# A change to a kernel

A Trainium2 kernel in raw Bass. Each change is traced through the code before it is run; then its result is given, and at the end why.

## The inputs

From the reference program:

~~~python
D_MODEL = 1024
BATCH = 1
SEQ = 512
DEPTH = 1
CHUNK = 64
N_HEADS = 8
HEAD_DIM = 64
D_ATTN = N_HEADS * HEAD_DIM
LEFT_CHUNKS = 8
BAND = (LEFT_CHUNKS + 1) * CHUNK
REL_CLIP = 128
N_REL = 2 * REL_CLIP + 1
D_CONV = D_MODEL // 2
CONV_W = 31
N_BRANCH = 2
D_IN = 2 * D_CONV + 3 * D_ATTN + N_BRANCH * D_MODEL
PEER_HEADS = 8
PEER_NKEYS = 128
PEER_N = PEER_NKEYS * PEER_NKEYS
PEER_DQ = 256
PEER_DH = PEER_DQ // 2
PEER_TOPK = 16
PEER_BLOCK = 128
EPS = 1e-6
NEG_INF = -1e30
kernel_name = 'hybrid_conv_chunkattn_peer_adaln'
_drawn_inputs = setup_inputs
def setup_inputs(seed: int = 0) -> dict:
    key = jax.random.key(seed)
    ks = jax.random.split(key, 24)
    f32 = jnp.float32
    def nrm(k, shape, scale):
        return jax.random.normal(k, shape, f32) * scale
    L, D = DEPTH, D_MODEL
    return {
        'x': nrm(ks[0], (BATCH, SEQ, D), 1.0),
        'c': nrm(ks[1], (BATCH, D), 1.0),
        'w_ada': nrm(ks[2], (L, D, 6 * D), 0.5 * D ** -0.5),
        'b_ada': nrm(ks[3], (L, 6 * D), 0.02),
        'norm1_g': 1.0 + nrm(ks[4], (L, D), 0.1),
        'norm2_g': 1.0 + nrm(ks[5], (L, D), 0.1),
        'w_in': nrm(ks[6], (L, D, D_IN), D ** -0.5),
        'conv_dw': nrm(ks[7], (L, CONV_W, D_CONV), CONV_W ** -0.5),
        'conv_b': nrm(ks[8], (L, D_CONV), 0.02),
        'conv_ln_g': 1.0 + nrm(ks[9], (L, D_CONV), 0.1),
        'conv_ln_b': nrm(ks[10], (L, D_CONV), 0.02),
        'w_conv_out': nrm(ks[11], (L, D_CONV, D), D_CONV ** -0.5),
        'q_norm_g': 1.0 + nrm(ks[12], (L, HEAD_DIM), 0.1),
        'k_norm_g': 1.0 + nrm(ks[13], (L, HEAD_DIM), 0.1),
        'rel_bias': nrm(ks[14], (L, N_HEADS, N_REL), 0.5),
        'w_attn_out': nrm(ks[15], (L, D_ATTN, D), D_ATTN ** -0.5),
        'w_out': nrm(ks[16], (L, D, D), D ** -0.5),
        'peer_wq': nrm(ks[17], (L, D, PEER_HEADS * PEER_DQ), D ** -0.5),
        'peer_keys': nrm(ks[18], (L, PEER_HEADS, 2, PEER_NKEYS, PEER_DH), PEER_DH ** -0.5),
        'peer_u': nrm(ks[19], (L, PEER_N, D), D ** -0.5),
        'peer_v': nrm(ks[20], (L, PEER_N, D), PEER_HEADS ** -0.5),
    }
def setup_inputs(seed=0):
    import zlib
    import numpy as np
    out = dict(_drawn_inputs(seed))
    spreads = {}
    factors = {'b_ada': 4.096,
     'norm1_g': 4.14,
     'norm2_g': 2.697,
     'conv_b': 8.0,
     'conv_ln_g': 4.216,
     'conv_ln_b': 23.077,
     'q_norm_g': 8.0,
     'k_norm_g': 8.0,
     'rel_bias': 4.995}
    for name, (base, spread) in spreads.items():
        noise = np.random.default_rng([zlib.crc32(name.encode()), seed]).standard_normal(out[name].shape)
        drawn = base * np.exp(spread * noise) if base else spread * noise
        out[name] = __import__('jax').numpy.asarray(drawn.astype(out[name].dtype))
    for name, factor in factors.items():
        out[name] = (out[name] * factor).astype(out[name].dtype)
    return out
~~~

## The kernel

This version passes the check below. Parts that the changes do not touch are left out, as marked.

~~~python
from contextlib import ExitStack
import numpy as np
import concourse.bass as bass
from concourse import mybir
ACT = mybir.ActivationFunctionType
ALU = mybir.AluOpType
AX = mybir.AxisListType
F32 = mybir.dt.float32
F32R = mybir.dt.float32r
U32 = mybir.dt.uint32
P = 128
T = 512
D = 1024
DC = D // P
TT = T // P
EPS = 1e-6
HEADS = 8
HD = 64
CHUNK = 64
TAPS = 31
CC = 4
PH = 8
TOPK = 16
NKEY = 128
LOWEST = -3.0e38
MASKED = -1e30
RING = 4
# ... lines 28 to 34 stand in the diff
GLU0, QK0, V0, MIX0 = 0, 8, 16, 20
MIX = []
for _m in range(DC):
    MIX += [("gate", _m, 0), ("gate", _m, 1)]
    if _m == 1:
# ... lines 40 to 42 left out
WOUT0 = MIX0 + len(MIX)
WQ0 = WOUT0 + DC
FRONT = WQ0 + 2 * PH
SLABS = NKEY
VBASE = FRONT + SLABS
UNITS = VBASE + SLABS
TB = 32
SC = 5
LAG = 3
ND = T - P
DT = ND // P
GT = DT
# ... lines 55 to 67 left out
DOTS_A = EARLY_DOTS + G_TURNS * G_DOTS
LATE_TURNS = (SLABS - 4 - G_LAST) // 4
assert DOTS_A + 4 * (LATE_TURNS + 1) == PICKS
ACT_HOTS = (1, 3, 4, 6, 7)
C_RING = 8
# ... lines 73 to 79 stand in the diff
            return ctx.enter_context(nc.sbuf_tensor("sb_" + name, shape, dt))
        def sem(name):
            return ctx.enter_context(nc.semaphore(name))
        w_hi = sb("w_hi", [P, RING, 1024], F32R)
        w_lo = sb("w_lo", [P, RING, 1024], F32R)
        act_hi = sb("act_hi", [P, DC, T], F32R)
        act_lo = sb("act_lo", [P, DC, T], F32R)
        mix_hi = sb("mix_hi", [P, DC, T], F32R)
        mix_lo = sb("mix_lo", [P, DC, T], F32R)
        stage = sb("stage", [P, RING, 1024])
        x = sb("x", [P, DC, T])
        wide = sb("wide", [P, DC, T])
        par = sb("par", [P, PAR_COLS])
        const = sb("const", [P, 6 * P])
        htok = sb("htok", [P, D])
        selt = htok[0:16, :]
        mod = sb("mod", [P, ADA])
        small = sb("small", [P, 160])
        scr = sb("scr", [P, 13952])
        ident = const[:, 0:P]
        ones = const[:, P:2 * P]
# ... lines 101 to 104 left out
        def col(name, i=0, n=1):
            return par[:, COL[name][0] + i:COL[name][0] + i + n]
        def at(off, shape):
            n = int(np.prod(shape))
            v = scr[:, off:off + n]
            if len(shape) == 2:
                return v.rearrange("p (a b) -> p a b", b=shape[1])
            if len(shape) == 3:
                return v.rearrange("p (a b c) -> p a b c", b=shape[1], c=shape[2])
            return v
        vtok = at(0, [TT, 512])
        y = at(2048, [CC, T])
        U_W = TAPS - 1 + T
        u = at(4096, [CC, U_W])
        toep = at(6272, [2, T])
        r1 = 7296
        ada = at(r1, [4, 1024])
        ada2 = at(0, [2, 1024])
        cond2 = at(6272, [1024])
        pt = at(r1, [2, TT, T])
# ... lines 125 to 131 stand in the diff
        keys = at(8192, [2 * PH, NKEY])
        qf = at(10240, [2, T])
        IJW = 3
        wf = wide[:, :, :].rearrange("p a b -> p (a b)")
        def wat(off, n):
# ... lines 137 to 155 left out
        atile = at(8 * ND, [2, 4, ND])
        cf = at(8192, [2, ND])
        fin = at(9216, [2, T])
        rows = x[:, :, :].rearrange("p (s a) t -> p s (a t)", s=4)
        acc = at(10240, [1024])
        idx3 = at(13184, [2, P]).bitcast(U32)
        w3 = at(13440, [P])
        dots = at(13568, [P])
        g3 = at(13696, [P])
        dot4 = at(13824, [4])
        idxc = at(13840, [4]).bitcast(U32)
        bank = [ctx.enter_context(nc.psum_tensor(f"bank{b}", [P, 512], F32)) for b in range(8)]
# ... lines 168 to 174 stand in the diff
        ada_in = [sem(f"ada_in{i}") for i in range(4)]
        ada2_in = [sem(f"ada2_in{i}") for i in range(2)]
        cond_in = sem("cond_in")
        w_in = [sem(f"w_in{i}") for i in range(RING)]
        toep_in = [sem(f"toep_in{i}") for i in range(2)]
# ... lines 180 to 183 left out
        gw_out = [sem(f"gw_out{i}") for i in range(2)]
        out_in = [sem(f"out_in{i}") for i in range(2)]
        w_round = sem("w_round")
        w_split = sem("w_split")
        w_used = sem("w_used")
# ... lines 189 to 196 stand in the diff
        ms_ok = sem("ms_ok")
        rt_ok = sem("rt_ok")
        a_pre = sem("a_pre")
        a_hi = sem("a_hi")
        a_lo = sem("a_lo")
# ... lines 202 to 241 left out
        ht_ok = sem("ht_ok")
# ... lines 243 to 256 left out
        def sums_read(n):
# ... lines 258 to 263 left out
            if n < WOUT0:
                kind = MIX[n - MIX0]
                return (m_ok, kind[1] + 1) if kind[0] == "out" else (sig_ok, CC + 2 * kind[1] + kind[2] + 1)
            return (x2_ok, n - WOUT0 + 1) if n < WQ0 else (qf_ok, n - WQ0 + 1)
        block = ctx.enter_context(nc.Block())
        @block.sync
        def _(sp):
            for i in range(2):
                half = slice(i * DC // 2, (i + 1) * DC // 2)
                sp.dma_start(x[:, half, :], x_d[half].rearrange("c p t -> p c t")).then_inc(x_in[i], 16)
            def load(n, slot, src):
                if not isinstance(n, int) or n >= RING:
                    sp.wait_ge(w_split, n - RING + 1)
                return sp.dma_start(stage[:, slot, :], src.rearrange("a p n -> p (a n)"))
# ... lines 278 to 284 stand in the diff
            for n in range(2, RING):
                load(n, n, w_front[n:n + 1]).then_inc(w_in[n], 16)
            with sp.Fori(1, FRONT // RING) as turn:
                for slot in range(RING):
                    load(turn * RING + slot, slot, w_front[bass.ds(turn * RING + slot, 1)]).then_inc(w_in[slot], 16)
            with sp.Fori(0, SLABS // RING) as turn:
                for slot in range(RING):
                    load(turn * RING + (FRONT + slot), slot, u_d[bass.ds(turn * RING + slot, 1)]).then_inc(w_in[slot], 16)
            def slab_load(k, s, first=False):
                if not first:
                    sp.wait_ge(c_mul, k * 4 - 4)
                for i in range(2):
                    sp.wait_ge(a_out[i], k * 32 + 32)
# ... lines 298 to 302 left out
            for s in range(2):
                sp.wait_ge(gw_out[s], 16 * G_TURNS)
            slab_load(0, 0, True)
            def v_loads(half, s):
                for slot in range(RING):
                    load(half * RING + (VBASE + slot), slot, v_d[bass.ds(half * RING + slot, 1)]).then_inc(w_in[slot], 16)
# ... lines 309 to 312 left out
            with sp.Fori(0, SLABS // RING // 2 - 1) as tt2:
# ... lines 314 to 316 left out
            sp.dma_start(wide[:, :, :], x2_d.rearrange("c p t -> p c t")).then_inc(x2_in, 16)
            for m in range(DC):
                sp.wait_ge(fin_ok, m + 1)
                sp.dma_start(out_d[m], fin[:, m % 2, :]).then_inc(out_in[m % 2], 16)
            for i in range(2):
                sp.wait_ge(out_in[i], 16 * DC // 2)
# ... lines 323 to 328 stand in the diff
                pool.dma_start(toep[:, h % 2, :], toep_d[:, h, :]).then_inc(toep_in[h % 2], 16)
                pool.wait_ge(toep_in[h % 2], 16 * (h // 2 + 1))
                nc.gpsimd.memset(toep[0:CHUNK, h % 2, T - CHUNK:T], MASKED).then_inc(msk_ok, 1)
            pool.wait_ge(o_ok, HEADS)
# ... lines 333 to 339 stand in the diff
                pool.wait_ge(w_round, n + 1)
                if isinstance(n, int):
                    pool.wait_ge(w_split, n)
                else:
                    pool.nop(nofuse=True)
                nc.gpsimd.tensor_tensor(w_lo[:, slot, :], stage[:, slot, :], w_hi[:, slot, :].bitcast(F32),
                                        ALU.subtract).then_inc(w_split, 1)
            for n in range(POOL_FIRST, WQ0 + 4):
                split_unit(n, n % RING)
            pool.wait_ge(a_pre, 2 * DC)
            pool.dma_start(x2_d.rearrange("c p t -> p c t"), x[:, :, :]).then_inc(x2_out, 16)
# ... lines 351 to 391 left out
        def round_unit(act, n, slot):
            act.wait_ge(w_in[slot], 16 * (n // RING + 1) if isinstance(n, int) else n[1])
            nn = n if isinstance(n, int) else n[0]
            if not isinstance(n, int) or n >= RING:
                act.wait_ge(w_used, nn - RING + 1)
            nc.scalar.activation(w_hi[:, slot, :], stage[:, slot, :], ACT.Copy).then_inc(w_round, 1)
        @block.scalar
        def _(act):
# ... lines 400 to 407 stand in the diff
                if used > 0:
                    act.wait_ge(sq_used, used)
                nc.scalar.activation(sq[:, squares % 2, :], src, ACT.Square).then_inc(sq_ok, 1)
                squares += 1
            for m in range(DC):
                if m % (DC // 2) == 0:
# ... lines 414 to 430 stand in the diff
                norm_chunk(m, 0, small[:, 8 + m:9 + m], mod[:, m:m + 1])
            round_unit(act, 2, 2)
            def evac(n):
                pb = UB[n % 4][:, :]
                act.wait_ge(w_used, n + 1)
# ... lines 436 to 441 left out
                elif n < V0:
                    nc.scalar.activation(wide[:, n - QK0, :], pb, ACT.Copy).then_inc(qk_ok, 1)
# ... lines 444 to 448 left out
            act.wait_ge(ms_ok, 2)
            nc.scalar.activation(rstd[0:16, :], rstd[0:16, :], ACT.Sqrt).then_inc(rt_ok, 1)
            for tt in range(TT):
# ... lines 452 to 455 left out
                nc.scalar.activation(vtok[:, tt, :], UB[tt][:, :], ACT.Copy).then_inc(v_ok, 1)
            for n in range(MIX0, MIX0 + 3):
                round_unit(act, n, n % RING)
            for s in range(HEADS * TT + LAG + 1):
                if s < HEADS * TT:
                    n = (s % TT + 1) * P
                    act.wait_ge(sb_ok, s + 1)
                    nc.scalar.activation(sc[:, s % SC, 0:n], sc[:, s % SC, 0:n], ACT.Exp,
                                         bias=small[:, 120 + s % 8:121 + s % 8],
                                         accum_out=small[:, 128 + s % 8:129 + s % 8]).then_inc(e_ok, 1)
                r = s - 1
                if 0 <= r < HEADS * TT:
                    n = (r % TT + 1) * P
                    act.wait_ge(ri_ok, r + 1)
                    nc.scalar.activation(sc[:, r % SC, 0:n], sc[:, r % SC, 0:n], ACT.Copy,
                                         scale=small[:, 136 + r % 8:137 + r % 8]).then_inc(p_ok, 1)
                r = s - LAG
                if 0 <= r < HEADS * TT:
# ... lines 474 to 478 left out
                    nc.scalar.activation(pt[:, h % 2, 0:q + 1, q * P:(q + 1) * P],
                                         UB[r % 2][:, 0:n].rearrange("p (b q) -> p b q", q=P),
                                         ACT.Copy).then_inc(pt_ok, 1)
                if r in (2 * TT, 4 * TT, 6 * TT):
                    pair = r // (2 * TT) - 1
                    act.wait_ge(o_ok, 2 * pair + 2)
                    nc.scalar.activation(mix_hi[:, CC + pair, :], UB[2 + pair % 2][:, :], ACT.Copy).then_inc(a_hi, 1)
                    hi += 1
            act.wait_ge(o_ok, HEADS)
# ... lines 488 to 494 stand in the diff
                if kind[0] == "gate":
                    _, m, br = kind
                    act.wait_ge(w_used, n + 1)
                    if m >= 2:
                        act.wait_ge(m_ok, m - 1)
                    nc.scalar.activation(gate[:, 2 * (m % 2) + br, :], UB[n % 4][:, :], ACT.Sigmoid).then_inc(sig_ok, 1)
            for n in range(MIX0, WOUT0):
# ... lines 502 to 504 left out
                if n == MIX0 + 1:
# ... lines 506 to 508 left out
                    act.wait_ge(ms_ok, 4)
                    nc.scalar.activation(rstd, rstd, ACT.Sqrt).then_inc(rt_ok, 1)
                if n == MIX0 + 3:
                    for i in range(CC):
                        act.wait_ge(y_nrm, i + 1)
                        nc.scalar.activation(y[:, i, :], y[:, i, :], ACT.Silu, scale=col("ln_g", i),
                                             bias=col("ln_b", i)).then_inc(y_act, 1)
                        act.wait_ge(y_act, i + 1)
                        nc.scalar.activation(mix_hi[:, i, :], y[:, i, :], ACT.Copy).then_inc(a_hi, 1)
                        hi += 1
            def merged_round(m):
                nonlocal hi
                if m == 0:
                    act.wait_ge(w_used, WOUT0 - 1)
                act.wait_ge(m_ok, m + 1)
                nc.scalar.activation(act_hi[:, m, :], wide[:, m, :], ACT.Copy).then_inc(a_hi, 1)
# ... lines 525 to 527 left out
            for n in range(WOUT0, WQ0):
                m = n - WOUT0 - 1
                if m >= 0:
                    act.wait_ge(x2_ok, m + 1)
                    square(x[:, m, :], squares - 1)
                round_unit(act, n + 3, (n + 3) % RING)
# ... lines 534 to 540 stand in the diff
                    half = int(m == DC - 1)
                    act.wait_ge(ht_ok, 4 * half + 4)
                    nc.scalar.activation(htok[:, half * 512:half * 512 + 512], XB[half][:, :], ACT.Copy).then_inc(ht_cp, 1)
            def wq_evac(c):
                n = WQ0 + c
# ... lines 546 to 548 left out
                nc.scalar.activation(qf[:, c % 2, :], UB[n % 4][:, :], ACT.Copy).then_inc(qf_ok, 1)
            def ks_evac(c):
                act.wait_ge(ks_ok, c + 1)
                nc.scalar.activation(scores[:, :, c, :], XB[c % 2][:, :].rearrange("p (t k) -> p t k", t=TT),
                                     ACT.Copy).then_inc(sc_ok, 1)
# ... lines 554 to 576 left out
            for q in range(G_FIRST):
# ... lines 578 to 583 left out
                if q - 1 in LIST_SLABS:
                    tt = LIST_SLABS.index(q - 1)
                    act.wait_ge(ijt_ok, tt + 1)
                    for c in range(3):
                        nc.scalar.activation(ijt[:, c, tt * P:(tt + 1) * P], XB[tt % 2][:, c * P:(c + 1) * P],
                                             ACT.Copy, scale=-1.0 if c == 1 else 1.0).then_inc(ijt_cp, 1)
            def g_turn(it, first):
                n_hot = len(ACT_HOTS)
                for b in range(G_UNITS):
                    for c0 in range(0, n_hot, 2):
# ... lines 594 to 602 left out
                        for c in some:
                            wcol = ijt[:, 2, bass.ds(it * (2 * TB) + (8 * b + ACT_HOTS[c]), 1)]
                            act.wait_ge(z_ok, it * (n_hot * G_UNITS) + (b * n_hot + c + 1))
                            nc.scalar.activation(hot[:, ACT_HOTS[c], 1, :], zsq[:, (b * n_hot + c) % 2, :], ACT.Relu,
                                                 scale=-4.0, bias=wcol).then_inc(hotw_ok, 1)
# ... lines 608 to 626 left out
            def coefficients(r, b):
                act.wait_ge(c_mul, r + 1)
                act.wait_ge(w_used, r + (VBASE - C_RING + 1))
                nc.scalar.activation(mix_hi[:, b % C_RING, 0:ND], cf[:, b % 2, :], ACT.Copy).then_inc(c_hi, 1)
# ... lines 631 to 647 left out
            def slab_end():
# ... lines 649 to 652 left out
                act.dma_start(a_d[SLABS - 1], ga[:, 1, :]).then_inc(a_out[1], 16)
# ... lines 654 to 658 left out
        def _(dve):
            count = {"step": 0}
            def link(ins):
                count["step"] += 1
                ins.then_inc(step, 1)
                dve.wait_ge(step, count["step"])
            def mark(ins):
                count["step"] += 1
                ins.then_inc(step, 1)
                return count["step"]
            def split_unit(n, slot):
                dve.wait_ge(w_round, n + 1)
                nc.vector.tensor_tensor(w_lo[:, slot, :], stage[:, slot, :], w_hi[:, slot, :].bitcast(F32),
                                        ALU.subtract).then_inc(w_split, 1)
            lo = 0
            def lo_part(dst, src, hi_ap):
                nonlocal lo
                dve.wait_ge(a_hi, lo + 1)
                nc.vector.tensor_tensor(dst, src, hi_ap.bitcast(F32), ALU.subtract).then_inc(a_lo, 1)
                lo += 1
            def ada_unit(n, src, by, arrived, value):
                dve.wait_ge(arrived, value)
                nc.vector.tensor_tensor_reduce(src, src, by, 1.0, 0.0, ALU.mult, ALU.add,
                                               mod[:, n:n + 1]).then_inc(ada_used, 1)
            def ada_rest(n):
                if n == ADA_FIRST:
                    dve.wait_ge(cond_ok, 2)
                ada_unit(n, ada2[:, n % 2, :], cond2, ada2_in[n % 2], 16 * ((n - ADA_FIRST) // 2 + 1))
            dve.wait_ge(par_in, 32)
            link(nc.vector.tensor_scalar(small[:, 40:41], col("qg"), HD ** -0.5, None, ALU.mult))
            def norm_scale(width):
                count["ms"] = count.get("ms", 0) + 1
                nc.vector.tensor_scalar(rstd, STAT[:, :], 1.0 / width, EPS, ALU.mult, ALU.add).then_inc(ms_ok, 1)
# ... lines 692 to 725 stand in the diff
                for k in range(first, min(first + n, CC * TAPS)):
                    pair, k2 = divmod(k, 2 * TAPS)
                    w, i = k2 // 2, 2 * pair + k2 % 2
                    src, wt = u[:, i, w:w + T], col("dw", i * TAPS + w)
                    if w == 0:
                        dve.wait_ge(u_ok, i + 1)
                        dve.wait_ge(msk_ok, 1)
                        ins = nc.vector.tensor_scalar(y[:, i, :], src, wt, col("conv_b", i), ALU.mult, ALU.add)
                    else:
                        dve.wait_ge(tap_ok, k - 1)
                        ins = nc.vector.scalar_tensor_tensor(out=y[:, i, :], in0=src, scalar=wt, in1=y[:, i, :],
                                                             op0=ALU.mult, op1=ALU.add)
                    ins.then_inc(tap_ok, 1)
                return first + n
            done = 0
            for n in range(MIX0):
                if n <= V0:
                    split_unit(n + 2, (n + 2) % RING)
                if n == V0:
                    split_unit(n + 3, (n + 3) % RING)
                j = n - 1
                if 0 <= j < QK0 and j % 2 == 1:
                    i = j // 2
                    dve.wait_ge(w_used, j + 1)
                    dve.wait_ge(sig_ok, i + 1)
                    nc.vector.tensor_tensor(u[:, i, TAPS - 1:], tmp[:, i % 2, :], UB[j % 4][:, :],
                                            ALU.mult).then_inc(u_ok, 1)
                if n == V0:
                    dve.wait_ge(sq_used, 2 * DC)
                    count["ms"] += 1
                    nc.vector.tensor_scalar(rstd[0:16, :], STAT[0:16, :], 1.0 / HD, EPS, ALU.mult, ALU.add
                                            ).then_inc(ms_ok, 1)
                    dve.wait_ge(rt_ok, 2)
                    nc.vector.reciprocal(rstd[0:16, :], rstd[0:16, :]).then_inc(ms_ok, 1)
# ... lines 760 to 771 left out
            def o_lo(pair):
                nonlocal lo
                dve.wait_ge(a_hi, lo + 1)
                nc.vector.tensor_tensor(mix_lo[:, CC + pair, :], UB[2 + pair % 2][:, :],
                                        mix_hi[:, CC + pair, :].bitcast(F32), ALU.subtract).then_inc(a_lo, 1)
                lo += 1
            for s in range(HEADS * TT + 1):
                if s < HEADS * TT:
# ... lines 780 to 788 left out
                    nc.vector.tensor_scalar(small[:, 120 + s % 8:121 + s % 8], small[:, 112 + s % 8:113 + s % 8], -1.0,
                                            None, ALU.mult).then_inc(sb_ok, 1)
# ... lines 791 to 800 left out
            def merge(m):
                n = MIX0 + MIX.index(("out", m))
                dve.wait_ge(w_used, n + 1)
                dve.wait_ge(sig_ok, CC + 2 * m + 2)
# ... lines 805 to 808 left out
                nc.vector.tensor_tensor(wide[:, m, :], gate[:, 2 * (m % 2), :], gate[:, 2 * (m % 2) + 1, :],
                                        ALU.add).then_inc(m_ok, 1)
            dve.wait_ge(tap_ok, CC * TAPS)
            nc.vector.memset(small[:, 60:61], 0.0).then_inc(conv_ok, 1)
# ... lines 813 to 853 left out
            link(nc.vector.tensor_tensor(mod[:, n1:ADA], mod[:, n1:ADA], col("b_ada", n1, ADA - n1), ALU.add))
# ... lines 855 to 857 left out
            def topk(tt, h):
# ... lines 859 to 861 left out
                last = {}
# ... lines 863 to 974 left out
            def multiply(r, t, b):
# ... lines 976 to 981 left out
                nc.vector.tensor_tensor(cf[:, b % 2, :].rearrange("p (b t) -> p b t", t=TB),
                                        atile[:, s, b % 4, :].rearrange("p (b t) -> p b t", t=TB),
                                        gtile[:, s, :, b % 4, :], ALU.mult).then_inc(c_mul, 1)
            def coef_lo(r, b):
                dve.wait_ge(c_hi, r + 1)
                nc.vector.tensor_tensor(mix_lo[:, b % C_RING, 0:ND], cf[:, b % 2, :],
                                        mix_hi[:, b % C_RING, 0:ND].bitcast(F32), ALU.subtract).then_inc(c_lo, 1)
# ... lines 989 to 997 left out
            def v_turn(t, last):
                for b in range(C_RING):
# ... lines 1000 to 1009 left out
                    nc.vector.scalar_tensor_tensor(out=acc, in0=rows[:, b % 4, :], scalar=w3[:, bass.ds(r, 1)],
                                                   in1=acc, op0=ALU.mult, op1=ALU.add).then_inc(acc_ok, 1)
# ... lines 1012 to 1016 left out
            for m in range(DC):
# ... lines 1018 to 1020 left out
                nc.vector.scalar_tensor_tensor(out=fin[:, m % 2, :], in0=bank[m][:, :],
                                               scalar=mod[:, 5 * DC + m:5 * DC + m + 1], in1=wide[:, m, :],
                                               op0=ALU.mult, op1=ALU.add).then_inc(fin_ok, 1)
        @block.tensor
        def _(pe):
            sums = 0
            def sum_squares(m, n, lhs=None, out=None):
                nonlocal sums
                pe.wait_ge(sq_ok, sums + 1)
                nc.tensor.matmul(STAT[:, :] if out is None else out, ones if lhs is None else lhs,
                                 sq[:, sums % 2, :], start=(m == 0), stop=(m == n - 1)).then_inc(sq_used, 1)
                sums += 1
            def product(out, slot, dcs, rhs_hi, rhs_lo, col0=0):
                for i, dc in enumerate(dcs):
# ... lines 1035 to 1037 left out
                    last = nc.tensor.matmul(out, w_lo[:, slot, w], rhs_hi[:, dc, :], start=False,
                                            stop=(i == len(dcs) - 1))
                return last
            def unit(n, rhs_hi, rhs_lo, first_lo=None):
                pe.wait_ge(w_split, n + 1)
# ... lines 1043 to 1047 left out
                for dc in range(DC):
                    pe.wait_ge(a_lo, first_lo + dc + 1)
                    w = slice(dc * P, (dc + 1) * P)
                    nc.tensor.matmul(UB[n % 4][:, :], w_hi[:, n % RING, w], rhs_hi[:, dc, :], start=(dc == 0), stop=False)
                    nc.tensor.matmul(UB[n % 4][:, :], w_hi[:, n % RING, w], rhs_lo[:, dc, :], start=False, stop=False)
# ... lines 1053 to 1072 stand in the diff
                for j in (n, n + 1):
                    if dc == 0:
                        pe.wait_ge(w_split, j + 1)
                        if j >= 4:
                            pe.wait_ge(*sums_read(j - 4))
                    out = UB[j % 4][:, :]
                    nc.tensor.matmul(out, w_hi[:, j % RING, w], act_hi[:, dc, :], start=(dc == 0), stop=False)
                    nc.tensor.matmul(out, w_hi[:, j % RING, w], act_lo[:, dc, :], start=False, stop=False)
                    last = nc.tensor.matmul(out, w_lo[:, j % RING, w], act_hi[:, dc, :], start=False, stop=(dc == DC - 1))
                    if dc == DC - 1:
# ... lines 1083 to 1103 stand in the diff
                if n > QK0:
                    sum_squares(n - 1 - QK0, DC, sel[:, n - 1 - QK0, :], STAT[0:16, :])
            sum_squares(DC - 1, DC, sel[:, DC - 1, :], STAT[0:16, :])
            pe.wait_ge(selt_in, 16)
            pe.wait_ge(w_split, MIX0)
            for tt in range(TT):
                pe.wait_ge(*sums_read(V0 - 4 + tt))
                t = slice(tt * P, (tt + 1) * P)
                for dc in range(DC):
                    w = slice(dc * P, (dc + 1) * P)
                    nc.tensor.matmul(UB[tt][:, :], act_hi[:, dc, t], w_hi[:, :, w], start=(dc == 0), stop=False)
                    nc.tensor.matmul(UB[tt][:, :], act_hi[:, dc, t], w_lo[:, :, w], start=False, stop=False)
                    last = nc.tensor.matmul(UB[tt][:, :], act_lo[:, dc, t], w_hi[:, :, w], start=False,
                                            stop=(dc == DC - 1))
                if tt < TT - 1:
                    last.then_inc(v_sum, 1)
                else:
                    last.then_inc(w_used, RING)
                for m in range(max(0, 3 * tt - 3), min(3 * tt, 8)):
                    if m == 0:
                        pe.wait_ge(ms_ok, 3)
# ... lines 1125 to 1130 left out
            for s in range(HEADS * TT + LAG + 1):
                if s < HEADS * TT:
                    h, q = divmod(s, TT)
                    base = HD * (h % 2)
# ... lines 1135 to 1137 left out
                    nc.tensor.matmul(SB[s % 4][:, 0:n], wide[base:base + HD, h // 2, q * P:(q + 1) * P],
                                     wide[base:base + HD, 4 + h // 2, 0:n], start=True, stop=True).then_inc(s_ok, 1)
                r = s - LAG
                if 0 <= r < HEADS * TT:
# ... lines 1142 to 1144 left out
                    for b in range(r % TT + 1):
                        last = nc.tensor.transpose(UB[r % 2][:, b * P:(b + 1) * P], sc[:, r % SC, b * P:(b + 1) * P], ident)
                    last.then_inc(t_ok, 1)
                r = s - LAG - 1
                if r >= 0 and r % TT == TT - 1:
                    h = r // TT
                    pair = h // 2
                    if pair >= 2 and h % 2 == 0:
                        pe.wait_ge(a_lo, DC + pair - 1)
                    pe.wait_ge(pt_ok, r + 1)
                    base = HD * (h % 2)
                    for kb in range(TT):
                        last = nc.tensor.matmul(UB[2 + pair % 2][base:base + HD, kb * P:T],
                                                vtok[:, kb, h * HD:(h + 1) * HD], pt[:, h % 2, kb, kb * P:T],
                                                start=(kb == 0), stop=(kb == TT - 1))
                    last.then_inc(o_ok, 1)
            pe.wait_ge(pt_ok, HEADS * TT)
            pe.wait_ge(sb_ok, HEADS * TT)
            def mix_unit(n):
                kind = MIX[n - MIX0]
                if kind[0] == "gate":
                    if n - MIX0 < 4 and n % 4 >= 2:
                        pe.wait_ge(a_lo, DC + CC)
# ... lines 1168 to 1170 left out
                pe.wait_ge(w_split, n + 1)
# ... lines 1172 to 1174 left out
                if m == 0:
                    pe.wait_ge(a_lo, DC + 2 * CC)
                product(UB[n % 4][:, :], n % RING, range(CC), mix_hi, mix_lo)
                product(XB[m % 2][:, :], n % RING, range(CC, 2 * CC), mix_hi, mix_lo).then_inc(w_used, 1)
            pe.wait_ge(conv_ok, 1)
            mix_unit(MIX0)
            for i in range(CC):
                last = nc.tensor.matmul(XB[0][:, :], ones, y[:, i, :], start=(i == 0), stop=(i == CC - 1))
            last.then_inc(y_sum, 1)
            mix_unit(MIX0 + 1)
            for i in range(CC):
                sum_squares(i, CC)
            for n in range(MIX0 + 2, WOUT0):
                mix_unit(n)
            merged_lo = DC + 2 * CC
# ... lines 1190 to 1198 stand in the diff
                if c == 0:
                    pe.wait_ge(ht_cp, 2)
                if c >= 2:
                    pe.wait_ge(sc_ok, c - 1)
                for tt in range(TT):
                    last = nc.tensor.matmul(XB[c % 2][:, tt * P:(tt + 1) * P], qf[:, c % 2, tt * P:(tt + 1) * P],
                                            keys[:, c, :], start=True, stop=True)
                last.then_inc(ks_ok, 1)
# ... lines 1207 to 1213 stand in the diff
            pe.wait_ge(keys_in, 16)
            key_scores(0)
            for c in range(2, 2 * PH):
                unit(WQ0 + c, act_hi, act_lo)
                key_scores(c - 1)
            key_scores(2 * PH - 1)
            pe.wait_ge(sc_ok, 2 * PH)
            def slab(t, per, b):
                q = t * per + b
                pe.wait_ge(w_split, q + (FRONT + 1))
# ... lines 1224 to 1234 left out
            for q in range(EARLY_SLAB, G_FIRST):
                slab(0, 4, q)
                if q in LIST_SLABS:
# ... lines 1238 to 1241 left out
                    for c in range(3):
                        last = nc.tensor.transpose(XB[tt % 2][:, c * P:(c + 1) * P], ijw[:, c, :], ident)
                    last.then_inc(ijt_ok, 1)
            pe.wait_ge(ijt_cp, 3 * DT)
            def g_turn(it, first):
                for b in range(G_UNITS):
                    slab(it, G_UNITS, G_FIRST + b)
                    for t in range(8 * b, 8 * b + 8):
# ... lines 1250 to 1256 left out
                        last = nc.tensor.matmul(bank[j % 4][:, (t % 4) * P:(t % 4 + 1) * P], hot[:, t % 8, 0, :],
                                                hot[:, t % 8, 1, :], start=True, stop=True)
                        if t % 4 == 3:
                            last.then_inc(g_ok, 1)
# ... lines 1261 to 1267 left out
            def v_slab(r, b, first=False, final=False):
                pe.wait_ge(w_split, r + (VBASE + 1))
                pe.wait_ge(c_lo, r + 1)
                for m in range(DC):
# ... lines 1272 to 1277 left out
                    last = nc.tensor.matmul(bank[m][:, 0:ND], w_lo[:, slot, w], mix_hi[:, c, 0:ND], start=False, stop=final)
                last.then_inc(w_used, 1)
# ... lines 1280 to 1287 left out
            for m in range(DC):
                nc.tensor.transpose(bank[m][:, ND:T], acc[:, m * P:(m + 1) * P], ident).then_inc(t3_ok, 1)
def layouts(i):
    f = lambda a: np.ascontiguousarray(np.asarray(a))
    def units(w):
        k, n = w.shape
        return w.reshape(k // P, P, n // P, P).transpose(2, 1, 0, 3).reshape(n // P, P, k)
    def cols(v):
        return np.asarray(v).reshape(-1, P).T
    w = {k: np.asarray(v) for k, v in i.items()}
    w_in = units(w["w_in"][0])
    w_mix = np.concatenate([units(w["w_conv_out"][0]), units(w["w_attn_out"][0])], axis=2)
    order = []
    for b in range(CC):
        order += [w_in[CC + b], w_in[b]]
    order += [w_in[8 + m] for m in range(12)]
# ... lines 1304 to 1315 stand in the diff
    const[:, 2 * P:3 * P] = np.arange(P)
    for m in range(8):
        const[0:64, 3 * P + 16 * m + 2 * m] = 1.0
        const[64:128, 3 * P + 16 * m + 2 * m + 1] = 1.0
    const[:, 4 * P:4 * P + 16] = np.arange(16)
    const[:, 5 * P:6 * P] = -np.arange(P)
    selt = np.zeros((16, 8 * P), np.float32)
    for m in range(8):
        selt[2 * m, m * P:m * P + 64] = 1.0
        selt[2 * m + 1, m * P + 64:(m + 1) * P] = 1.0
    rel = np.clip(np.arange(P)[:, None] - np.arange(T)[None, :] + 384, -128, 128) + 128
    toep = w["rel_bias"][0][:, rel].transpose(1, 0, 2)
    keys = w["peer_keys"][0].reshape(2 * PH, NKEY, P).transpose(2, 0, 1)
# ... lines 1329 to 1335 stand in the diff
def kernel(**inputs):
    import concourse.bacc as bacc
    from concourse.bass_utils import run_bass_kernel_spmd
    arrays = layouts(inputs)
    nc = bacc.Bacc("TRN2", target_bir_lowering=False, num_devices=1)
    aps = [nc.dram_tensor(f"{k}_dram", a.shape, F32, kind="ExternalInput").ap() for k, a in arrays.items()]
    g_d = nc.dram_tensor("g_scratch", (ND // TB, P, NKEY * TB), F32, kind="Internal").ap()
    a_d = nc.dram_tensor("a_scratch", (SLABS, P, ND), F32, kind="Internal").ap()
    x2_d = nc.dram_tensor("x2_scratch", (DC, P, T), F32, kind="Internal").ap()
    out_d = nc.dram_tensor("out_dram", (DC, P, T), F32, kind="ExternalOutput").ap()
    block_program(nc, *aps, g_d, a_d, x2_d, out_d)
    r = run_bass_kernel_spmd(nc, [{f"{k}_dram": a for k, a in arrays.items()}], core_ids=[0])
    return np.ascontiguousarray(r.results[0]["out_dram"].reshape(1, D, T).transpose(0, 2, 1))
~~~

## The check

Each version is built for the chip and then run in the instruction-level simulator with its race detector on. The run must end, and the outputs must be finite and agree with the reference within bounds. A version can fail by a data race, a semaphore race, a deadlock, NaN or inf, wrong values, a read of memory that it has not written, or a refusal by the build. The simulator fills memory that was never written with NaN and refuses most reads of bytes that still belong to an earlier tile. The race detector takes semaphore waits and drains, with what follows from them, as order. Queue order serves between TensorE's matmuls and transposes, except in the row-tile case below; on another engine it does not order a compute instruction's write after an earlier compute instruction's read, whatever the distance. It also counts as data races, when nothing orders them, two engines on one PSUM bank and 32-partition quadrant, reads included; two matmuls from different row tiles of one tiling mode into one bank and quadrant; and two Pool instructions in which different Q7 cores both read or both write the same 16 partitions, the cores being counted from each operand's start partition. A wait on an engine's compute instruction covers its earlier compute instructions. Most reads of SBUF or PSUM bytes last written under another tensor's name are refused, padding included.

## Change 1, to the kernel above

~~~diff
--- before.py
+++ after.py
@@ -28,7 +28,7 @@
 COL = {}
 _at = 0
 for _name, _n in (("b_ada", 6 * DC), ("g1", DC), ("g2", DC), ("dw", CC * TAPS), ("conv_b", CC),
-                  ("ln_g", CC), ("ln_b", CC), ("qg", 1), ("kg", 1), ("c", DC)):
+                  ("ln_g", CC), ("ln_b", CC), ("qg", 1), ("kg", 1)):
     COL[_name] = (_at, _n)
     _at += _n
 PAR_COLS = _at
@@ -73,7 +73,7 @@
 C_LEAD = 3
 ADA = 6 * DC
 ADA_FIRST = 2 * DC
-def block_program(nc, w_front, w_ada1, w_ada, c_d, par_d, const_d, selt_d, x_d, toep_d, keys_d, u_d, v_d, u_rows_d, g_d, a_d, x2_d, out_d):
+def block_program(nc, w_front, w_ada, c_d, par_d, const_d, selt_d, x_d, toep_d, keys_d, u_d, v_d, u_rows_d, g_d, a_d, x2_d, out_d):
     ctx = ExitStack()
     with ctx:
         def sb(name, shape, dt=F32):
@@ -125,7 +125,8 @@
         gate = at(r1, [4, T])
         sq = at(11392, [2, T])
         rstd = at(12416, [T])
-        nrm = at(11392, [5, T])
+        cond = at(0, [1024])
+        nrm, NS = at(11392, [5, T]), (0, 1, 3, 4)
         sc = at(11392, [SC, T])
         tmp = at(12928, [2, T])
         scores = at(0, [TT, 2 * PH, NKEY])
@@ -168,7 +169,6 @@
         SB = bank[0:4]
         STAT, XB = bank[1], (bank[2], bank[3])
         UB = bank[4:8]
-        AB = (bank[0], bank[2], bank[3], bank[6], bank[7])
         par_in = sem("par_in")
         x_in = [sem(f"x_in{i}") for i in range(2)]
         selt_in = sem("selt_in")
@@ -189,8 +189,6 @@
         cond_ok = sem("cond_ok")
         ada_used = sem("ada_used")
         mod_ok = sem("mod_ok")
-        rc_ok = sem("rc_ok")
-        rs_ok = sem("rs_ok")
         n_pre = sem("n_pre")
         sq_ok = sem("sq_ok")
         sq_used = sem("sq_used")
@@ -278,7 +276,7 @@
             for n in range(ADA_FIRST):
                 if n >= 4:
                     sp.wait_ge(ada_used, n - 3)
-                sp.dma_start(ada[:, n % 4, :], w_ada1[n]).then_inc(ada_in[n % 4], 16)
+                sp.dma_start(ada[:, n % 4, :], w_ada[n]).then_inc(ada_in[n % 4], 16)
                 if n in (3, 5):
                     slot = (n - 3) // 2
                     load(slot, slot, w_front[slot:slot + 1]).then_inc(w_in[slot], 16)
@@ -323,6 +321,10 @@
         @block.gpsimd
         def _(pool):
             nc.gpsimd.memset(u[:, :, 0:TAPS - 1], 0.0).then_inc(msk_ok, 1)
+            for n in range(2):
+                pool.wait_ge(w_round, n + 1)
+                nc.gpsimd.tensor_tensor(w_lo[:, n, :], stage[:, n, :], w_hi[:, n, :].bitcast(F32),
+                                        ALU.subtract).then_inc(w_split, 1)
             for h in range(HEADS):
                 if h >= 2:
                     pool.wait_ge(sb_ok, TT * (h - 1))
@@ -333,7 +335,7 @@
             for n in range(ADA_FIRST, ADA):
                 if n >= ADA_FIRST + 2:
                     pool.wait_ge(ada_used, n - 1)
-                pool.dma_start(ada2[:, n % 2, :], w_ada[n - ADA_FIRST]).then_inc(ada2_in[n % 2], 16)
+                pool.dma_start(ada2[:, n % 2, :], w_ada[n]).then_inc(ada2_in[n % 2], 16)
             pool.wait_ge(m_ok, DC)
             pool.dma_start(keys[:, :, :], keys_d).then_inc(keys_in, 16)
             def split_unit(n, slot):
@@ -400,8 +402,9 @@
             act.dma_start(par[:, :], par_d).then_inc(par_in, 16)
             act.dma_start(const[:, :], const_d).then_inc(par_in, 16)
             act.dma_start(selt, selt_d).then_inc(selt_in, 16)
-            act.wait_ge(par_in, 32)
-            nc.scalar.activation(small[:, 32:32 + DC], col("c", 0, DC), ACT.Silu).then_inc(cond_ok, 1)
+            act.dma_start(cond, c_d.to_broadcast([P, D])).then_inc(cond_in, 16)
+            act.wait_ge(cond_in, 16)
+            nc.scalar.activation(cond, cond, ACT.Silu).then_inc(cond_ok, 1)
             squares = 0
             def square(src, used):
                 nonlocal squares
@@ -414,17 +417,17 @@
                     act.wait_ge(x_in[m // (DC // 2)], 16)
                 square(x[:, m, :], squares - 1)
             act.wait_ge(ms_ok, 1)
-            nc.scalar.activation(small[:, 44:44 + TT], small[:, 44:44 + TT], ACT.Sqrt).then_inc(rt_ok, 1)
+            nc.scalar.activation(rstd, rstd, ACT.Sqrt).then_inc(rt_ok, 1)
             for n in range(2):
                 round_unit(act, n, n % RING)
             hi = 0
             def norm_chunk(m, done, scale, shift):
                 nonlocal hi
                 act.wait_ge(n_pre, done + m + 1)
-                nc.scalar.activation(nrm[:, m % 5, :], nrm[:, m % 5, :], ACT.Identity, scale=scale, bias=shift
+                nc.scalar.activation(nrm[:, NS[m % 4], :], nrm[:, NS[m % 4], :], ACT.Identity, scale=scale, bias=shift
                                      ).then_inc(a_pre, 1)
                 act.wait_ge(a_pre, done + m + 1)
-                nc.scalar.activation(act_hi[:, m, :], nrm[:, m % 5, :], ACT.Copy).then_inc(a_hi, 1)
+                nc.scalar.activation(act_hi[:, m, :], nrm[:, NS[m % 4], :], ACT.Copy).then_inc(a_hi, 1)
                 hi += 1
             for m in range(DC):
                 act.wait_ge(mod_ok, m + 1)
@@ -488,7 +491,7 @@
             nc.scalar.activation(mix_hi[:, CC + 3, :], UB[3][:, :], ACT.Copy).then_inc(a_hi, 1)
             hi += 1
             act.dma_start(cond2, c_d.to_broadcast([P, D])).then_inc(cond_in, 16)
-            act.wait_ge(cond_in, 16)
+            act.wait_ge(cond_in, 32)
             nc.scalar.activation(cond2, cond2, ACT.Silu).then_inc(cond_ok, 1)
             def mix_evac(n):
                 kind = MIX[n - MIX0]
@@ -534,7 +537,7 @@
             act.wait_ge(x2_ok, DC)
             square(x[:, DC - 1, :], squares - 1)
             act.wait_ge(ms_ok, 5)
-            nc.scalar.activation(small[:, 44:44 + TT], small[:, 44:44 + TT], ACT.Sqrt).then_inc(rt_ok, 1)
+            nc.scalar.activation(rstd, rstd, ACT.Sqrt).then_inc(rt_ok, 1)
             for m in range(DC):
                 norm_chunk(m, DC, small[:, 16 + m:17 + m], mod[:, 3 * DC + m:3 * DC + m + 1])
                 if m in (5, DC - 1):
@@ -692,34 +695,36 @@
                 dve.wait_ge(rt_ok, count["ms"])
                 link(nc.vector.reciprocal(rstd, rstd))
             def normalised(first, beside):
-                count["ms"] = count.get("ms", 0) + 1
-                nc.vector.tensor_scalar(small[:, 44:44 + TT], STAT[:, 0:TT], 1.0 / D, EPS, ALU.mult, ALU.add
-                                        ).then_inc(ms_ok, 1)
-                dve.wait_ge(rt_ok, count["ms"])
-                nc.vector.reciprocal(small[:, 44:44 + TT], small[:, 44:44 + TT]).then_inc(rc_ok, 1)
+                norm_scale(D)
                 base = lo
-                dve.wait_ge(rs_ok, int(not first) + 1)
                 for m in range(DC + 2):
                     if m < DC:
-                        if m >= 5:
-                            dve.wait_ge(a_lo, base + m - 4)
+                        if m >= 4:
+                            dve.wait_ge(a_lo, base + m - 3)
                             if not first:
-                                dve.wait_ge(ht_ok, m - 4)
-                        nc.vector.tensor_tensor(nrm[:, m % 5, :], x[:, m, :], STAT[:, :], ALU.mult).then_inc(n_pre, 1)
+                                dve.wait_ge(ht_ok, m - 3)
+                        nc.vector.tensor_tensor(nrm[:, NS[m % 4], :], x[:, m, :], rstd, ALU.mult).then_inc(n_pre, 1)
                     if m >= 2:
-                        lo_part(act_lo[:, m - 2, :], nrm[:, (m - 2) % 5, :], act_hi[:, m - 2, :])
+                        lo_part(act_lo[:, m - 2, :], nrm[:, NS[(m - 2) % 4], :], act_hi[:, m - 2, :])
                     beside(m)
             link(nc.vector.tensor_scalar(small[:, 48:48 + DC], col("b_ada", DC, DC), 1.0, None, ALU.add))
+            def ada_first(n):
+                c = n // 2 if n % 2 else DC + n // 2
+                ada_unit(c, ada[:, n % 4, :], cond, ada_in[n % 4], 16 * (n // 4 + 1))
             def first_norm(m):
                 if m < DC:
+                    for n in (2 * m, 2 * m + 1):
+                        if n >= 3:
+                            ada_first(n)
                     dve.wait_ge(ada_used, 2 * m + 2)
-                    mark(nc.vector.scalar_tensor_tensor(out=small[:, 8 + m:9 + m], in0=AB[m % 5][:, 0:1],
+                    mark(nc.vector.scalar_tensor_tensor(out=small[:, 8 + m:9 + m], in0=mod[:, DC + m:DC + m + 1],
                                                         scalar=small[:, 48 + m:49 + m], in1=col("g1", m),
                                                         op0=ALU.add, op1=ALU.mult))
-                    nc.vector.tensor_tensor(mod[:, m:m + 1], AB[m % 5][:, 1:2], col("b_ada", m), ALU.add
+                    nc.vector.tensor_tensor(mod[:, m:m + 1], mod[:, m:m + 1], col("b_ada", m), ALU.add
                                             ).then_inc(mod_ok, 1)
-                if m in (0, 1):
-                    split_unit(m, m)
+            dve.wait_ge(cond_ok, 1)
+            for n in range(3):
+                ada_first(n)
             dve.wait_ge(sq_used, DC)
             normalised(True, first_norm)
             def conv(first, n):
@@ -1053,20 +1058,6 @@
                     last = nc.tensor.matmul(UB[n % 4][:, :], w_lo[:, n % RING, w], rhs_hi[:, dc, :], start=False,
                                             stop=(dc == DC - 1))
                 last.then_inc(w_used, 1)
-            def token_squares(m):
-                nonlocal sums
-                pe.wait_ge(sq_ok, sums + 1)
-                for tt in range(TT):
-                    last = nc.tensor.matmul(STAT[:, tt:tt + 1], sq[:, sums % 2, tt * P:(tt + 1) * P], ones[:, 0:1],
-                                            start=(m == 0 and tt == 0), stop=(m == DC - 1 and tt == TT - 1))
-                last.then_inc(sq_used, 1)
-                sums += 1
-            def spread(n):
-                pe.wait_ge(rc_ok, n + 1)
-                for tt in range(TT):
-                    last = nc.tensor.matmul(STAT[:, tt * P:(tt + 1) * P], small[:, 44 + tt:45 + tt].to_broadcast([P, P]),
-                                            ident, start=True, stop=True)
-                last.then_inc(rs_ok, 1)
             def pair_chunk(n, dc, first_lo):
                 pe.wait_ge(a_lo, first_lo + dc + 1)
                 w = slice(dc * P, (dc + 1) * P)
@@ -1083,21 +1074,8 @@
                         last.then_inc(w_used, 1)
             pe.wait_ge(par_in, 32)
             for m in range(DC):
-                token_squares(m)
-            pe.wait_ge(cond_ok, 1)
-            for n in range(ADA_FIRST):
-                if n == 4:
-                    spread(0)
-                pe.wait_ge(ada_in[n % 4], 16 * (n // 4 + 1))
-                if n >= 10 and n % 2 == 0:
-                    pe.wait_ge(mod_ok, n // 2 - 4)
-                for k in range(DC):
-                    last = nc.tensor.matmul(AB[n // 2 % 5][:, n % 2:n % 2 + 1], ada[:, n % 4, k * P:(k + 1) * P],
-                                            small[:, 32 + k:33 + k], start=(k == 0), stop=(k == DC - 1))
-                last.then_inc(ada_used, 1)
-                if n % 2 and n // 2 >= 2:
-                    pair_chunk(0, n // 2 - 2, 0)
-            for dc in (DC - 2, DC - 1):
+                sum_squares(m, DC)
+            for dc in range(DC):
                 pair_chunk(0, dc, 0)
             for n in range(2, V0):
                 unit(n, act_hi, act_lo)
@@ -1190,9 +1168,8 @@
             for n in range(WOUT0, WQ0):
                 unit(n, act_hi, act_lo, merged_lo if n == WOUT0 else None)
                 if n > WOUT0:
-                    token_squares(n - 1 - WOUT0)
-            token_squares(DC - 1)
-            spread(1)
+                    sum_squares(n - 1 - WOUT0, DC)
+            sum_squares(DC - 1, DC)
             h2_lo = merged_lo + DC
             def key_scores(c):
                 pe.wait_ge(qf_ok, c + 1)
@@ -1207,7 +1184,7 @@
             for m in range(DC + 2):
                 if m < DC:
                     pe.wait_ge(a_pre, DC + m + 1)
-                    nc.tensor.transpose(XB[m // 4][:, m % 4 * P:(m % 4 + 1) * P], nrm[:, m % 5, GT * P:(GT + 1) * P],
+                    nc.tensor.transpose(XB[m // 4][:, m % 4 * P:(m % 4 + 1) * P], nrm[:, NS[m % 4], GT * P:(GT + 1) * P],
                                         ident).then_inc(ht_ok, 1)
                 if m >= 2:
                     pair_chunk(WQ0, m - 2, h2_lo)
@@ -1304,12 +1281,13 @@
     for kind in MIX:
         order.append(w_in[20 + DC * kind[2] + kind[1]] if kind[0] == "gate" else w_mix[kind[1]])
     order += list(units(w["w_out"][0])) + list(units(w["peer_wq"][0]))
-    w_ada1 = units(w["w_ada"][0])[:ADA_FIRST].reshape(2, DC, P, D)[::-1].transpose(1, 0, 2, 3).reshape(ADA_FIRST, P, D)
-    w_ada2 = w["w_ada"][0].T.reshape(ADA, P, D)[ADA_FIRST:]
+    w_ada = w["w_ada"][0].T.reshape(ADA, P, D)
+    w_ada = np.concatenate([w_ada[:ADA_FIRST].reshape(2, DC, P, D)[::-1].transpose(1, 0, 2, 3).reshape(ADA_FIRST, P, D),
+                            w_ada[ADA_FIRST:]])
     dw = w["conv_dw"][0].reshape(TAPS, CC, P).transpose(2, 1, 0).reshape(P, CC * TAPS)
     par = np.concatenate([cols(w["b_ada"][0]), cols(w["norm1_g"][0]), cols(w["norm2_g"][0]), dw,
                           cols(w["conv_b"][0]), cols(w["conv_ln_g"][0]), cols(w["conv_ln_b"][0]),
-                          np.tile(w["q_norm_g"][0], 2)[:, None], np.tile(w["k_norm_g"][0], 2)[:, None], cols(w["c"])], axis=1)
+                          np.tile(w["q_norm_g"][0], 2)[:, None], np.tile(w["k_norm_g"][0], 2)[:, None]], axis=1)
     const = np.zeros((P, 6 * P), np.float32)
     const[:, 0:P] = np.eye(P)
     const[:, P:2 * P] = 1.0
@@ -1329,7 +1307,7 @@
     u = w["peer_u"][0].reshape(NKEY, NKEY, DC, P).transpose(1, 3, 2, 0).reshape(NKEY, P, D)
     v = w["peer_v"][0].reshape(NKEY, NKEY, D).transpose(1, 0, 2)
     return {
-        "w_front": f(np.stack(order)), "w_ada1": f(w_ada1), "w_ada": f(w_ada2), "c": f(w["c"]), "par": f(par), "const": const,
+        "w_front": f(np.stack(order)), "w_ada": f(w_ada), "c": f(w["c"]), "par": f(par), "const": const,
         "selt": selt, "x": f(w["x"][0].T.reshape(DC, P, T)), "toep": f(toep), "keys": f(keys), "u": f(u), "v": f(v),
         "u_rows": f(w["peer_u"][0]),
     }
~~~

### Trace

1. Hunks in order.
   - `COL` loses `("c", DC)`.
   - The signature drops `w_ada1`.
   - `cond = at(0, [1024])` is added, and `nrm` is now indexed through `NS = (0, 1, 3, 4)`.
   - `AB`, `rc_ok` and `rs_ok` go.
   - Sync loads `w_ada[n]` into `ada`.
   - Pool gains two splits of units 0 and 1 (`w_round` -> `w_lo` -> `w_split`), and its `ada2` load index becomes `w_ada[n]`.
   - ACT loads `cond` and applies Silu to it. Sqrt acts on `rstd`, `norm_chunk` uses `NS`, and the later `cond_in` wait becomes 32.
   - DVE: `normalised` uses `norm_scale(D)` and four slots, `ada_first` is new, and `split_unit(m, m)` is removed from `first_norm`.
   - PE: `token_squares`, `spread` and the ada matmuls go. `sum_squares` writes all of `STAT`, and the pair chunks run in one loop.
   - Host: `w_ada` is rebuilt and `c` leaves `par`.

2. Host layout. `w_ada.T.reshape(48, 128, 1024)` holds output block c as [P, D]. The first 16 become (2, 8), reversed and transposed, so entry n=2m is block 8+m and n=2m+1 is block m. `ada_first` has `c = n // 2 if n % 2 else DC + n // 2`: n=0 gives 8, n=1 gives 0, n=15 gives 7. These match. Blocks 16 to 47 keep their place, so `w_ada[n]` in the Pool loop is right. The dict order fits the signature, and `par` and `COL` both lose the same 8 columns.

3. Do the `nrm` slots meet `rstd`? Slots start at 11392, 11904, 12416, 12928 and 13440. `rstd` is at 12416, which is slot 2, and `NS` skips it. The last slot ends at 13952, the width of `scr`. `sq` covers slots 0 and 1. DVE waits `sq_used >= 8` before the first pass, so PE has finished reading there.

4. Slot reuse. At m=4, NS[0] is rewritten after `a_lo >= base + 1`, which is the lo part of chunk 0, issued at m=2. That part itself waited for `a_hi`, so ACT's accesses are done. At m=7 the wait is base+4, chunk 3, issued at m=5. On the second pass `ht_ok >= m - 3` adds the transpose of chunk m-4. At m=7 it needs four transposes. PE reaches transpose 3 after `pair_chunk(WQ0, 0)`, which needs lo part 0, already issued. No cycle appears.

5. Statistic counts. The first pass makes `ms_ok` 1. The V0 statistic gives 2 and its reciprocal 3. The conv one gives 4, and the last gives 5. ACT waits 1, 2, 4 and 5 and PE waits 3, as printed. `norm_scale` takes `rt_ok` from `count["ms"]`, and `link` makes the reciprocal visible before `rstd` is used. The Trainium skill's Vector engine page warns that a DVE read after write needs a semaphore, and this one has it. `sum_squares` uses `ones` as the stationary operand, so all 128 rows of bank 1 are written before DVE reads them.

6. `cond` and `ada`. The DMA raises `cond_in` to 16, ACT waits, and Silu raises `cond_ok` to 1. DVE waits that before `ada_first(0)`. The later load into `cond2` raises `cond_in` to 32, and the wait there is now 32. `cond` shares columns 0 to 1023 with `vtok`, but ACT writes `vtok` only after it has passed `mod_ok` 8, which follows unit 15.

7. Modulation chain. DVE runs units 0, 1, 2. At m=1 it runs 3 and waits `ada_used >= 4`. At m=7 it runs 14 and 15 and waits 16. Sync's load n waits `ada_used >= n - 3`: n=4 needs 1, n=15 needs 12. Slots 0 and 1 of the weight stage are loaded after n=3 and n=5, which need at most two units. `mod[:, DC + m]` and `mod[:, m]` are read after their reductions have completed. The chain advances.

8. Splits of units 0 and 1. Pool now issues, for n=0 and 1:
   `pool.wait_ge(w_round, n + 1)` then `ALU.subtract).then_inc(w_split, 1)`.
   DVE's first split comes after `normalised`: for n=0, `split_unit(2, 2)` does `dve.wait_ge(w_round, n + 1)`, here 3, and raises `w_split`. It does not wait on `w_split`. Before the change all three increments came from DVE, in one queue. Question: does anything put Pool's two increments before DVE's?

9. Following DVE backwards: `w_round` 3 comes from ACT's `round_unit(act, 2, 2)`, issued after eight `norm_chunk` calls. Those wait on `mod_ok`, `n_pre` and `a_pre`, all from DVE or ACT. Rounding unit 2 waits on `w_in[2]`, and has no `w_used` wait because n < RING. In `normalised`, DVE waits on `rt_ok`, `step`, `a_hi`, `a_lo`, `ada_in` and `ada_used`. None of these is raised by Pool, nor by PE after its `w_split` wait. `sq_used` precedes that wait. So no path leads from Pool's splits to DVE's increment. ACT having passed `w_round` 2 only permits Pool to start.

10. Consumers. At `pair_chunk(0, 0, 0)` PE waits `w_split >= 1`, then `>= 2`, and reads `w_lo` slots 0 and 1. The value 2 can be Pool's two increments, Pool's first plus DVE's for unit 2, or DVE's for units 2 and 3. In the second case `w_lo[:, 1]` may still be unwritten. Sync has the same exposure: the load of unit 4 waits `w_split >= 1` and overwrites `stage` slot 0, which Pool's first subtract reads. DVE's lone increment could meet that wait.

11. Is the ambiguity closed elsewhere? The later Pool `split_unit` carries `pool.wait_ge(w_split, n)` at its handover from DVE. The new handover from Pool to DVE has no such wait. In likely timing Pool finishes two 1024-column subtracts during the eight normalisation chunks, so the values would come out right. The order is one of timing only.

12. Weighing. Layout, slot reuse, statistics and modulation close. What remains is `w_split`, raised by Pool and DVE with nothing ordering them, while PE and Sync wait on exact counts. No hang or wrong value is certain on any schedule. The unordered increments would be met first, at PE's wait for 1 or 2, and a semaphore race is the forecast report. The data race on `w_lo` slot 1 or `stage` slot 0 is its consequence.

Verdict before the run: it fails with a semaphore race (chance of passing: 22 in 100).

### Result

The version failed with a semaphore race.

~~~text
SemaphoreRace: DVE (I-3722) increments semaphore 129:w_split from 2 to 3 and is not ordered after PE (I-7270)'s wait for it >= 1, which can be met by Pool (I-362) (incremented it to 1) and also by this update: on hardware the wait may pass after either.
~~~

## Trying a fix

Steps 8 to 11 found this: DVE (I-3722), `split_unit(2, 2)`, raises `w_split` from 2 to 3, unordered after PE (I-7270)'s wait for 1, which Pool (I-362) meets. DVE needs a wait for 2; later printed Pool splits already wait for their predecessors.

~~~diff
--- before.py
+++ after.py
@@ -744,4 +744,5 @@
                 return first + n
             done = 0
+            dve.wait_ge(w_split, 2)
             for n in range(MIX0):
                 if n <= V0:
~~~

DVE's first increment now follows both of Pool's, which are the ones the early PE and Sync waits count. Pool needs only `w_round` 2, raised before the normalisation chunks, so no cycle forms and the count 2 is exact. The main remaining risk is a second race hidden by the first, around `cond`, `rstd` or the reused `nrm` slots; the trace finds those closed. Chance of passing: 88 in 100.

The patched version passed the check.

The pass confirms that DVE's first increment now follows both of Pool's and that the new wait closes no cycle; the patched version was not run on a chip. The patch cures the fault: `dve.wait_ge(w_split, 2)` ties the count to units 0 and 1. It keeps the splits on Pool and gives up the freedom of DVE's first split to overlap them.

## Why change 1 failed

A wait for a count must not be satisfiable by one increment and also by another that is ordered neither after the first nor after the wait; the rule comes from the message. For PE's wait for 1, a DVE increment would be safe if ordered after that wait, or after the Pool increment which that wait counted, and the failing version gave neither. Before the change DVE made all three increments in one in-order queue, so the count implied which slots were split.

A chip is exposed too: with Pool late, PE could read `w_lo` slot 0 or 1 unwritten, and Sync's load of unit 4, which waits for 1, could overwrite `stage` slot 0 under Pool's subtract. Neither was run; the long normalisation before DVE's first split makes them unlikely in time, not ordered.

The trace in hindsight. The forecast was right. Step 8 raised the question, step 9 walked DVE's waits back and found no path from Pool's splits, and step 10 named the wait that the message reports. Steps 8 to 11 decide the case and hold. The result settles that the checker objects although the increments came in the intended order in its run. The patched version's pass agrees with steps 2 to 7, which found no other fault.

To carry over. When part of a counted sequence of increments moves to another engine, check at each handover that the next engine's first increment is ordered after the previous engine's increments or after the waits that count them. A wait for the previous engine's count, as here, is one way; another chain of waits serves as well. A wait on a shared upstream semaphore such as `w_round` does not order the two.
